# A change to a kernel

A Trainium2 kernel in raw Bass for eight cores. Each change is traced through the code before it is run; then its result is given, and at the end why.

## The inputs

From the reference program:

~~~python
D_MODEL = 1024
BATCH = 1
SEQ = 1024
DEPTH = 1
PLE_DIM = 256
EPS = 1e-6
RG_WIDTH = 512
RG_BLOCKS = 8
RG_BLOCK_DIM = RG_WIDTH // RG_BLOCKS
RG_CONV = 4
RG_C = 8.0
FOX_HEADS = 8
FOX_HEAD_DIM = 64
FOX_WIDTH = FOX_HEADS * FOX_HEAD_DIM
FOX_QBLOCK = 128
FOX_F_BIAS = 3.0
ML_HEADS = 4
ML_HEAD_DIM = 128
ML_WIDTH = ML_HEADS * ML_HEAD_DIM
ML_CHUNK = 128
ML_F_BIAS = 3.0
MIX_WIDTH = RG_WIDTH + FOX_WIDTH + ML_WIDTH
IN_SIZES = (RG_WIDTH, RG_WIDTH,
            FOX_WIDTH, FOX_WIDTH, FOX_WIDTH, FOX_HEADS, FOX_WIDTH,
            ML_WIDTH, ML_WIDTH, ML_WIDTH, ML_HEADS, ML_HEADS, ML_WIDTH, ML_WIDTH)
IN_WIDTH = sum(IN_SIZES)
kernel_name = "hybrid_rglru_fox_mlstm_parallel_heads"
_drawn_inputs = setup_inputs
def setup_inputs(seed: int = 0) -> dict:
    key = jax.random.key(seed)
    ks = jax.random.split(key, 20)
    def nrm(k, shape, scale):
        return scale * jax.random.normal(k, shape, jnp.float32)
    u = jax.random.uniform(ks[10], (DEPTH, RG_WIDTH), jnp.float32, minval=0.9, maxval=0.999)
    a0 = u ** (1.0 / RG_C)
    rg_lambda = jnp.log(a0) - jnp.log1p(-a0)
    return {
        "x": nrm(ks[0], (BATCH, SEQ, D_MODEL), 1.0),
        "p": nrm(ks[1], (DEPTH, BATCH, SEQ, PLE_DIM), 1.0),
        "norm_g": 1.0 + nrm(ks[2], (DEPTH, D_MODEL), 0.02),
        "w_in": nrm(ks[3], (DEPTH, D_MODEL, IN_WIDTH), D_MODEL ** -0.5),
        "rg_conv_w": nrm(ks[4], (DEPTH, RG_CONV, RG_WIDTH), RG_CONV ** -0.5),
        "rg_conv_b": nrm(ks[5], (DEPTH, RG_WIDTH), 0.01),
        "rg_wa": nrm(ks[6], (DEPTH, RG_BLOCKS, RG_BLOCK_DIM, RG_BLOCK_DIM), RG_BLOCK_DIM ** -0.5),
        "rg_ba": nrm(ks[7], (DEPTH, RG_WIDTH), 0.01),
        "rg_wx": nrm(ks[8], (DEPTH, RG_BLOCKS, RG_BLOCK_DIM, RG_BLOCK_DIM), RG_BLOCK_DIM ** -0.5),
        "rg_bx": nrm(ks[9], (DEPTH, RG_WIDTH), 0.01),
        "rg_lambda": rg_lambda,
        "fox_b_f": FOX_F_BIAS + nrm(ks[11], (DEPTH, FOX_HEADS), 0.5),
        "fox_q_g": 1.0 + nrm(ks[12], (DEPTH, FOX_HEAD_DIM), 0.02),
        "fox_k_g": 1.0 + nrm(ks[13], (DEPTH, FOX_HEAD_DIM), 0.02),
        "ml_b_i": nrm(ks[14], (DEPTH, ML_HEADS), 0.5),
        "ml_b_f": ML_F_BIAS + nrm(ks[15], (DEPTH, ML_HEADS), 0.5),
        "w_out": nrm(ks[16], (DEPTH, MIX_WIDTH, D_MODEL), (MIX_WIDTH ** -0.5) * ((2 * DEPTH) ** -0.5)),
        "ple_norm_g": 1.0 + nrm(ks[17], (DEPTH, D_MODEL), 0.02),
        "w_ple_gate": nrm(ks[18], (DEPTH, D_MODEL, D_MODEL), D_MODEL ** -0.5),
        "w_ple": nrm(ks[19], (DEPTH, PLE_DIM, D_MODEL), 0.5 * PLE_DIM ** -0.5),
    }
def setup_inputs(seed=0):
    import zlib
    import numpy as np
    out = dict(_drawn_inputs(seed))
    spreads = {}
    factors = {'rg_conv_b': 4.632,
     'rg_ba': 64.0,
     'rg_bx': 64.0,
     'fox_b_f': 25.064,
     'fox_q_g': 8.0,
     'fox_k_g': 8.0,
     'ml_b_f': 21.477,
     'ple_norm_g': 64.0}
    for name, (base, spread) in spreads.items():
        noise = np.random.default_rng([zlib.crc32(name.encode()), seed]).standard_normal(out[name].shape)
        drawn = base * np.exp(spread * noise) if base else spread * noise
        out[name] = __import__('jax').numpy.asarray(drawn.astype(out[name].dtype))
    for name, factor in factors.items():
        out[name] = (out[name] * factor).astype(out[name].dtype)
    return out
~~~

## The kernel

This version passes the check below. Parts that the changes do not touch are left out, as marked.

~~~python
from contextlib import ExitStack
import concourse.bass as bass
from concourse import mybir
ALU = mybir.AluOpType
ACT = mybir.ActivationFunctionType
AX_X = mybir.AxisListType.X
F32 = mybir.dt.float32
FR = mybir.dt.float32r
CORES = 8
P = 128
S = 1024
D = 1024
KD = D // P
HALF = 512
NB = S // P
OWN = NB - 1
OWN0 = OWN * P
PLE = 256
KP = PLE // P
EPS = 1e-6
KB = 1024
BIG = 1e30
RG_T = 4
RG_C = 8.0
FOX_H, FOX_D = 8, 64
FOX_R = FOX_D + 1
ML_H = 4
CH = 128
CV = CH + 2
NG = 16
ALL_GROUPS = ("fox_v", "rg_x", "ml_a", "ml_b", "fox_k")
OWN_GROUPS = ("ml_q", "fox_q", "ml_o", "ml_gate", "rg_gate", "fox_gate")
RING, OWN_RING = 10, 4
N_MAIN = KD * len(ALL_GROUPS)
TAIL = [("in", 5, k) for k in range(KD)] + [("ple", h, k) for h in range(2) for k in range(KP)]
TAIL += [("w_out", r, h) for r in (8, 9, 10, 11, 0, 1, 2, 3, 4, 5) for h in range(2)]
TAIL += [("w_out", r, h) for h in range(2) for r in (6, 7)]
N_TAIL = len(TAIL)
TAIL += [("w_gate", r, h) for r in range(4, 8) for h in range(2)]
TAIL_LAST = {KD - 1: 1, KD + KP - 1: 2, KD + 2 * KP - 1: 3}
T_GATE = N_MAIN + len(TAIL) - 8
AHEAD = 5
LATE = [("w_gate", r, h) for r in range(4) for h in range(2)]
OWN_STEPS = [("in", g, k) for g in range(5) for k in range(KD)]
O_RG = 4 * KD
BESIDE = [("own", O_RG + j) for j in range(4)] + [("tail", j) for j in range(4)]
BESIDE += [("own", O_RG + 4), ("tail", 4), ("own", O_RG + 5), ("own", O_RG + 6), ("tail", 5), ("own", O_RG + 7), ("tail", 6),
           ("tail", 7)]
BESIDE += [("tail", n) for n in range(KD, N_TAIL)]
N_BESIDE = len(BESIDE) - 4
H_ORDER = [i // 2 + KD // 2 * (i % 2) for i in range(KD)]
OWN_LAST = {KD * g + KD - 1: g + 1 for g in range(5)}
OWN_AT = {
    1: {24 + 4 * i: i for i in range(KD)},
    2: {7 + 3 * i: 8 + i for i in range(KD)},
    3: {},
    4: {**{1 + 3 * i: 16 + i for i in range(KD)}, **{28 + 2 * i: 24 + i for i in range(KD)}},
}
SCORES_AT = (7, 10, 13, 16, 19, 22, 25, 28)
C_NG, C_PG, C_CW, C_CB, C_BA, C_BX, C_LAM, C_QG, C_KG, C_TINY, C_EPS, C_VP = 0, 8, 16, 32, 36, 40, 44, 48, 49, 50, 51, 52
N_PRM = 60
G_BIAS, G_VALID, G_PAD, G_KEEP = 0, 16, 24, 32
N_GC = 96
RD, RA = 12, 14
MD = 8
GD_RAW, GD_LOGS, GD_WEIGHTS, GD_MAXIMA, N_GD = 4, 8, 22, 26, 32
def bc(ap, n):
    return ap.unsqueeze(2).broadcast_to([ap.shape[0], ap.shape[1], n])
def bc1(ap, n):
    return ap.unsqueeze(1).broadcast_to([ap.shape[0], n, ap.shape[1]])
def chunks(group, first=0, end=KD):
    return range(KD * group + first, KD * group + end)
def main_freed(n):
    g, k = divmod(n, KD)
    if n >= N_MAIN:
        i = n - N_MAIN
        return ("last", TAIL_LAST[i]) if i in TAIL_LAST else ("tail", i + 1 - sum(1 for j in TAIL_LAST if j < i))
    if g == 0:
        return ("unit", KD) if k == KD - 1 else ("step", k + 1)
    if g == 1:
        return ("unit", KD + k + 1) if k % 2 else ("step", KD - 1 + k // 2 + 1)
    return ("unit", KD * (g + 1)) if k == KD - 1 else ("step", KD - 1 + RG_T + (KD - 1) * (g - 2) + k + 1)
def own_freed(j):
    if j in OWN_LAST:
        return "unit", OWN_LAST[j]
    return "step", j + 1 - sum(1 for i in OWN_LAST if i < j)
def load_order():
    order = [("main", n) for n in range(KD, RING)] + [("own", j) for j in range(OWN_RING)]
    order += [("main", n + RING) for n in range(KD)]
    for g in range(1, len(ALL_GROUPS)):
        for i in range(NB * KD):
            unit, k = divmod(i, KD)
            if g == 1 and unit % 2 and k in (3, 7):
                order.append(("main", KD + unit - 1 + k // 4 + RING))
            if g > 1 and unit == NB - 1:
                order.append(("main", KD * g + k + RING))
            if i in OWN_AT[g]:
                order.append(("own", OWN_AT[g][i] + OWN_RING))
    for i, (kind, n) in enumerate(BESIDE):
        if i == SCORES_AT[-1]:
            order += [("late", n) for n in range(len(LATE))]
        order.append(("main", N_MAIN + n + RING) if kind == "tail" else ("own", n + OWN_RING))
    order += [("main", N_MAIN + n + RING) for n in range(N_TAIL, len(TAIL))]
    return [(kind, n) for kind, n in order if n < {"main": N_MAIN + len(TAIL), "own": len(OWN_STEPS), "late": len(LATE)}[kind]]
def hybrid(nc, io):
    ctx = ExitStack()
    with ctx:
        BASE = 16512
        top = nc.sbuf_usable_end
        ctx.enter_context(nc.sbuf_tensor("arena", [P, (top - BASE - 96) // 4], F32))
        def at(name, shape, dt, off):
            size = 4
            for n in shape[1:]:
                size *= n
            assert BASE + off + size <= top, (name, off, size)
            return nc.alloc_sbuf_tensor_at(name, shape, dt, offset=BASE + off)
        def sem(name):
            return ctx.enter_context(nc.semaphore(name))
        xh = at("xh", [P, KD, S], FR, 0)
        xl = at("xl", [P, KD, S], FR, 32 * KB)
        o = 64 * KB
        main_h = [at(f"main_h{i}", [P, HALF], FR, o + 4 * KB * i) for i in range(RING)]
        main_l = [at(f"main_l{i}", [P, HALF], FR, o + 4 * KB * i + 2 * KB) for i in range(RING)]
        main_raw = [at(f"main_raw{i}", [P, HALF], F32, o + 4 * KB * i + 2 * KB) for i in range(RING)]
        o += 4 * KB * RING
        own_h = [at(f"own_h{i}", [P, HALF], FR, o + 4 * KB * i) for i in range(OWN_RING)]
        own_l = [at(f"own_l{i}", [P, HALF], FR, o + 4 * KB * i + 2 * KB) for i in range(OWN_RING)]
        own_raw = [at(f"own_raw{i}", [P, HALF], F32, o + 4 * KB * i + 2 * KB) for i in range(OWN_RING)]
        o += 4 * KB * OWN_RING
        RK = o
        xraw = [at(f"xraw{n}", [P, HALF], F32, RK + 2 * KB * n) for n in range(2 * KD)]
        zx = [at(f"zx{c}", [P, S], F32, RK + 4 * KB * c) for c in range(3)]
        xc = [at(f"xc{i}", [P, S], F32, RK + (12 + 4 * i) * KB) for i in range(2)]
        ra = at("ra", [P, S], F32, RK + 20 * KB)
        ri = at("ri", [P, S], F32, RK + 24 * KB)
        wad = at("wad", [P, 2, RG_T, P], F32, RK + 28 * KB)
        keys = at("keys", [FOX_R, FOX_H, S], F32, RK)
# ... lines 138 to 140 left out
        RV = RK + 32 * KB
# ... lines 142 to 147 left out
        RB = RV + 16 * KB
# ... lines 149 to 220 left out
        pS = ctx.enter_context(nc.psum_tensor("pS", [P, 2 * HALF], F32))
        pA0, pA1, pO, pT, pC, pV = [ctx.enter_context(nc.psum_tensor(n, [P, HALF], F32))
                                    for n in ("pA0", "pA1", "pO", "pT", "pC", "pV")]
        pA = [pA0, pA1]
        FOX_K_BANK = [(pA0, pA1, pV)[b % 3] for b in range(NB)]
        V_BANK = [pA0[:, :], pA1[:, :], pO[:, :], pT[:, :], pC[:, :], pV[:, :], pS[:, 0:HALF], pS[:, HALF:]]
# ... lines 227 to 268 left out
        def source(what):
            kind, n = what
            if kind == "main" and n < N_MAIN:
                return io["w_all"][n // KD, (n % KD) * P:(n % KD + 1) * P, :]
            if kind == "own":
                name, a, b = OWN_STEPS[n]
            else:
                name, a, b = TAIL[n - N_MAIN] if kind == "main" else LATE[n]
            if name == "in":
                return io["w_own"][a, b * P:(b + 1) * P, :]
# ... lines 279 to 281 left out
        def slot(what):
            kind, n = what
            if kind == "late":
                return late_h[n], late_l[n]
            return (main_h[n % RING], main_l[n % RING]) if kind == "main" else (own_h[n % OWN_RING], own_l[n % OWN_RING])
        @block.sync
        def _(sp):
            def load(kind, n):
                if kind == "main":
                    if n >= RING:
                        count, value = main_freed(n - RING)
                        sp.wait_ge({"unit": s_mu, "step": s_ms, "last": s_tu, "tail": s_ts}[count], value)
                    sp.dma_start(main_raw[n % RING][:, :], source((kind, n))).then_inc(l_main[n % RING], 16)
                elif kind == "own":
# ... lines 296 to 346 left out
        def _(pe):
            mm = nc.tensor.matmul
            tp = nc.tensor.transpose
            def step(bank, st_h, st_l, mv_h, mv_l, first, last):
                mm(bank, st_h, mv_h, start=first, stop=False)
                mm(bank, st_h, mv_l, start=False, stop=False)
                return mm(bank, st_l, mv_h, start=False, stop=last)
            def half(h):
                return slice(h * HALF, (h + 1) * HALF)
# ... lines 356 to 385 left out
            def beside(i):
                kind, n = BESIDE[i]
                if kind == "own":
                    own(n)
                    return
                pe.wait_ge(s_msp, N_MAIN + n + 1)
                hi, lo = slot(("main", N_MAIN + n))
                name, a, b = TAIL[n]
                if name == "in":
# ... lines 395 to 471 left out
            def gate_columns():
                pe.wait_ge(s_gx, 2)
                for b in range(NB):
                    last = mm(pV[:, 2 * NG * b:2 * NG * (b + 1)], gx[:, b * P:(b + 1) * P], ident[0:96, 0:2 * NG], start=True, stop=True)
                last.then_inc(s_gt, 1)
            def gate_sums():
                pe.wait_ge(s_gd, GD_LOGS)
                logs = gf[:, :, :].rearrange("p c b -> p (c b)")
                mm(pV[:, 0:64], tri, logs[:, 0:64], start=True, stop=False)
                mm(pV[:, 0:64], ones, gi[:, :, :].rearrange("p c b -> p (c b)"), start=False, stop=True)
                mm(pV[:, 64:96], tri, logs[:, 64:96], start=True, stop=True)
                mm(pV[:, 96:128], ones, logs[:, 64:96], start=True, stop=True).then_inc(s_gs, 1)
            def gate_maxima():
                pe.wait_ge(s_gd, GD_WEIGHTS)
                tp(pV[0:96, 128:256], mxw[:, 0:96], ident)
                tp(pV[0:96, 256:384], mxw[:, ML_H:96 + ML_H], ident).then_inc(s_gs, 1)
            def gate_spread():
                pe.wait_ge(s_gd, GD_MAXIMA)
                pe.wait_ge(s_rr, 2)
                mm(pT[:, :], ones[0:ML_H, :], tsp[0:ML_H, :, :].rearrange("p h t -> p (h t)"), start=True, stop=True)
                mm(pV[:, 384:388], ones[0:ML_H, :], msp[0:ML_H, :], start=True, stop=True)
                mm(pV[:, 388:392], peak[0:ML_H, :], ident[0:ML_H, 0:ML_H], start=True, stop=True).then_inc(s_gb, 1)
            def q_transposes(r):
                pe.wait_ge(s_kn, 1)
                pe.wait_ge(*((s_ins, 1) if r == 0 else (s_qs, 1)))
                for i in range(4):
                    last = tp(pT[0:FOX_R, i * P:(i + 1) * P], kn[0][:, 4 * r + i, :], ident)
                last.then_inc(s_qt, 1)
            def four_transposes(src, after, count):
                for wait in after:
                    pe.wait_ge(*wait)
                for i in range(4):
                    last = tp(pT[:, i * P:(i + 1) * P], src[:, i * P:(i + 1) * P], ident)
                last.then_inc(count, 1)
# ... lines 506 to 547 left out
            def own_k_transposes(q, after):
                pe.wait_ge(s_mk, NB * q + 1)
                pe.wait_ge(*after)
                for i in range(2):
                    last = tp(pT[:, i * P:(i + 1) * P], kw[0][:, i, :], ident)
                last.then_inc(s_okt, 1)
            def own_scores(q, after):
                pe.wait_ge(s_kTs, q + 1)
                pe.wait_ge(*after)
                for i in range(2):
                    last = mm(pT[:, i * P:(i + 1) * P], own_kT[:, i, :], ml_qT[:, 2 * q + i, :], start=True, stop=True)
                last.then_inc(s_osc, 1)
            def own_part(q, after):
                pe.wait_ge(s_oe, q + 1)
                pe.wait_ge(s_mv, NB * q + 1)
                pe.wait_ge(*after)
                for i in range(2):
                    last = mm(pT[:, i * CV:(i + 1) * CV], own_kT[:, i, :], vt[0][:, i, :], start=True, stop=True)
                last.then_inc(s_oin, 1)
# ... lines 567 to 581 left out
            def inter(q, after):
                pe.wait_ge(s_mc, q + 1)
                pe.wait_ge(*after)
                for i in range(2):
                    last = mm(pT[:, i * CV:(i + 1) * CV], ml_qT[:, 2 * q + i, :], ml_c[:, i, :], start=True, stop=True)
                last.then_inc(s_ix, 1)
            def ml_y_transposes():
                pe.wait_ge(s_md, 2 * MD)
                for i in range(ML_H):
                    last = tp(pT[:, i * P:(i + 1) * P], ml_n[:, i, 0:CH], ident)
                last.then_inc(s_yt, 1)
            def rg_gate_transposes():
                pe.wait_ge(s_og, 3)
                pe.wait_ge(s_kn, NB + 1)
                for i in range(4):
                    last = tp(pA0[:, i * P:(i + 1) * P], mg_t[:, i * P:(i + 1) * P], ident)
                last.then_inc(s_rgt, 1)
            def fox_y_transposes(r):
                pe.wait_ge(s_fo, 3 * r + 3)
                if r:
                    pe.wait_ge(s_yl, 3)
                for i in (2 * r, 2 * r + 1):
                    last = tp(pV[:, i * P:(i + 1) * P], fox_o[:, i * P:(i + 1) * P], ident)
                last.then_inc(s_yt, 1)
# ... lines 606 to 695 left out
        def _(act):
            af = nc.scalar.activation
            def half(h):
                return slice(h * HALF, (h + 1) * HALF)
            act.dma_start(prm[:, :], io["prm"]).then_inc(l_prm, 16)
            nc.scalar.preload_act_table_set("natural_log_exp_and_others")
            def main_hi(*chunks):
                for n in chunks:
                    i = n % RING
                    act.wait_ge(l_main[i], 16 * (n // RING + 1))
                    af(main_h[i][:, :], main_raw[i][:, :], ACT.Copy).then_inc(s_mh, 1)
            act.wait_ge(l_prm, 16)
            for k in range(KD):
                for h in range(2):
# ... lines 710 to 713 left out
                    if h == 0:
                        main_hi(k)
                if k == 2:
                    af(pre[:, 4:8], prm[:, C_LAM:C_LAM + 4], ACT.Abs).then_inc(s_pe, 1)
# ... lines 718 to 729 left out
            act.wait_ge(s_row, 2)
            main_hi(*range(KD, KD + 5))
            def values(b):
                act.wait_ge(s_mu, b + 1)
                af(vals[:, b, :], V_BANK[b], ACT.Identity, scale=rstd[:, b:b + 1]).then_inc(s_vs, 1)
# ... lines 735 to 741 left out
            def rg_conv(c):
                if c > 1:
                    act.wait_ge(s_rd, RD * (c - 2) + 11)
                for h in range(2):
                    act.wait_ge(s_zx, 2 * c + h + 1)
                    af(xc[c % 2][:, half(h)], zx[c % 3][:, half(h)], ACT.Identity, bias=prm[:, C_CB + c:C_CB + c + 1],
                       scale=prm[:, C_CW + 12 + c:C_CW + 13 + c]).then_inc(s_ci, 1)
            def rg_sigmoids(c):
                for h in range(2):
                    for gate, (to, bias) in enumerate(((ra, C_BA), (ri, C_BX))):
                        act.wait_ge(s_rgp, 4 * c + 2 * h + gate + 1)
                        if c == 0 and h == 0 and gate == 0:
                            act.wait_ge(s_pd, 2)
                        if c and h == 0 and gate == 0:
                            act.wait_ge(s_rd, RD * (c - 1) + 11)
                        af(to[:, half(h)], pS[:, half(gate)], ACT.Tanh, bias=prm[:, bias + c:bias + c + 1], scale=0.5)\
                            .then_inc(s_ra, 1)
            def rg_decays(c):
                if c == 0:
                    act.wait_ge(s_pd, 15)
                for h in range(2):
                    act.wait_ge(s_rd, RD * c + 1 + 2 * h)
                    af(zx[c % 3][:, half(h)], ra[:, half(h)], ACT.Tanh, scale=pre[:, 24 + c:25 + c]).then_inc(s_ra, 1)
                for h in range(2):
                    act.wait_ge(s_ra, RA * c + 5 + h)
                    af(ra[:, half(h)], ra[:, half(h)], ACT.Exp, scale=pre[:, 28 + c:29 + c]).then_inc(s_ra, 1)
            def rg_logs(c):
                nc.scalar.preload_act_table_set("natural_log_exp_and_others")
                for h in range(2):
                    act.wait_ge(s_rd, RD * c + 2 + 2 * h)
                    act.wait_ge(s_ra, RA * c + 5 + h)
                    af(ri[:, half(h)], zx[c % 3][:, half(h)], ACT.Ln, bias=prm[:, C_TINY:C_TINY + 1], scale=2.0)\
                        .then_inc(s_ra, 1)
                    act.wait_ge(s_ra, RA * c + 9 + 2 * h)
                    af(zx[c % 3][:, half(h)], zx[c % 3][:, half(h)], ACT.Ln, bias=cst[:, 3, 0:1]).then_inc(s_ra, 1)
            def rg_roots(c):
                for h in range(2):
                    act.wait_ge(s_rd, RD * c + 6 + h)
                    af(ri[:, half(h)], ri[:, half(h)], ACT.Exp, scale=0.5).then_inc(s_ra, 1)
            rg_conv(0)
            main_hi(*range(KD + 5, KD + 10))
            for h, bank in enumerate((pC, pV)):
                act.wait_ge(s_g, h + 1)
# ... lines 785 to 795 left out
            rg_conv(1)
            rg_roots(0)
            main_hi(*range(KD + 10, KD + 13))
            rg_sigmoids(1)
            rg_decays(1)
            main_hi(KD + 13)
            rg_conv(2)
            main_hi(KD + 14)
            rg_logs(1)
            act.wait_ge(s_gd, N_GD)
            af(w_inter[:, :], wi[:, :], ACT.Exp)
            af(den_floor[:, :], df[:, :], ACT.Exp)
            af(col_w[:, :, :], lw[:, :, 0:OWN], ACT.Exp).then_inc(s_gc, 1)
            act.wait_ge(s_eb, 1)
            for h in range(ML_H):
                af(ml_e[:, h, :], ml_e[:, h, :], ACT.Exp, bias=lw[:, h, OWN:NB], scale=-1.0).then_inc(s_ea, 1)
            main_hi(KD + 15)
            rg_roots(1)
            act.wait_ge(s_ou, 1)
            act.wait_ge(s_gt, 1)
            af(tok[:, :], pO[:, :], ACT.Identity, scale=r_own).then_inc(s_ot, 1)
            def squares(bank, count, value, n):
                act.wait_ge(count, value)
                if n:
                    act.wait_ge(s_kq, 2 * n - 1)
                af(sq[:, :], bank[:, :], ACT.Square).then_inc(s_sq, 1)
            def inverse_roots(n):
                rs = hs[:, 2 * (n % 2) + 1, :]
                act.wait_ge(s_kq, 2 * n + 2)
                if n > 1:
                    act.wait_ge(s_kn, n - 1)
                af(rs, hs[:, 2 * (n % 2), :], ACT.Ln).then_inc(s_kr, 1)
                act.wait_ge(s_kr, 2 * n + 1)
                af(rs, rs, ACT.Exp, scale=-0.5).then_inc(s_kr, 1)
            def gate_parts(done, bank, value, tanh):
                act.wait_ge(*done)
                af(value[:, :], bank[:, :], ACT.Identity, scale=r_own).then_inc(s_ot, 1)
                af(tanh[:, :], bank[:, :], ACT.Tanh, scale=half_r[:, OWN:OWN + 1]).then_inc(s_ot, 1)
            def queries_out(r):
                act.wait_ge(s_qt, r + 1)
                act.wait_ge(s_pd, 15)
                af(qT[0:FOX_R, 4 * r:4 * r + 4, :].rearrange("p h t -> p (h t)"), pT[0:FOX_R, :], ACT.Identity,
                   scale=pre[0:FOX_R, 0:1]).then_inc(s_qs, 1)
            def keys_out(b):
                act.wait_ge(s_kt, 2 * b + 1)
                if b == 0:
                    act.wait_ge(s_rd, RD * RG_T)
                af(keys[:, 0:4, b * P:(b + 1) * P], pS[0:FOX_R, 0:HALF].rearrange("p (h t) -> p h t", t=P), ACT.Copy)\
                    .then_inc(s_ka, 1)
            def ml_values(q, unit):
                act.wait_ge(s_mu, (2 + q) * NB + unit + 1)
                if unit == 2:
                    act.wait_ge(s_oin, q + 1)
                elif unit > 2 or q:
                    act.wait_ge(s_st, OWN * q + unit - 2 if unit > 2 else OWN - 1 + unit)
                else:
                    act.wait_ge(s_vo, 1)
                b = OWN if unit == 0 else unit - 1
                af(vt[unit % 2][:, :, 0:CH], pA[unit % 2][:, 2 * CH:].rearrange("p (h e) -> p h e", e=CH), ACT.Identity,
                   scale=rstd[:, b:b + 1]).then_inc(s_mv, 1)
            def probabilities(h):
                act.wait_ge(s_nm, h + 1)
                act.wait_ge(*((s_pt, 2 * h) if h else (s_kt, 2 * NB)))
                af(probs[:, :], pS[:, :], ACT.Exp, bias=fox_max[:, h:h + 1], accum_out=fox_den[:, h:h + 1])\
                    .then_inc(s_ex, 1)
            def probs_out(h):
                act.wait_ge(s_pt, 2 * h + 2)
                if h:
                    act.wait_ge(s_av, h)
                af(probsT[:, 4:8, :].rearrange("p j t -> p (j t)"), pC[:, :], ACT.Copy).then_inc(s_p1, 1)
            def own_keys_out(q):
                act.wait_ge(s_okt, q + 1)
                af(own_kT[:, :, :].rearrange("p h t -> p (h t)"), pT[:, 0:2 * CH], ACT.Copy).then_inc(s_kTs, 1)
            def own_part_out(q):
                act.wait_ge(s_oin, q + 1)
                af(ml_n[:, 2 * q:2 * q + 2, :].rearrange("p h e -> p (h e)"), pT[:, 0:2 * CV], ACT.Copy).then_inc(s_ins, 1)
            def state_out(q):
                act.wait_ge(s_st, OWN * (q + 1))
                if q:
                    act.wait_ge(s_ix, 1)
                af(ml_c[:, :, :].rearrange("p h e -> p (h e)"), pC[:, 0:2 * CV], ACT.Copy).then_inc(s_mc, 1)
            def y_out(wait, to, bank):
                act.wait_ge(*wait)
                af(to.rearrange("p e t -> p (e t)"), bank, ACT.Copy).then_inc(s_yh, 1)
            act.wait_ge(s_mqt, 1)
            af(ml_qT[:, :, :].rearrange("p h t -> p (h t)"), pT[:, :], ACT.Copy).then_inc(s_tr, 1)
            ml_values(0, 0)
            own_keys_out(0)
            ml_values(0, 1)
            rg_sigmoids(2)
            rg_decays(2)
            own_part_out(0)
            ml_values(0, 2)
            rg_conv(3)
            rg_logs(2)
            rg_roots(2)
            squares(pO, s_ou, 2, 0)
            inverse_roots(0)
            ml_values(0, 3)
            rg_sigmoids(3)
            rg_decays(3)
            ml_values(0, 4)
            queries_out(0)
            rg_logs(3)
            queries_out(1)
            ml_values(0, 5)
            rg_roots(3)
            main_hi(*chunks(3, 0, 2))
            ml_values(0, 6)
            main_hi(*chunks(3, 2, 6))
            ml_values(0, 7)
            main_hi(*chunks(3, 6))
            state_out(0)
            ml_values(1, 0)
            own_keys_out(1)
            ml_values(1, 1)
            own_part_out(1)
            for unit in range(2, NB - 1):
                ml_values(1, unit)
            main_hi(*chunks(4, 0, 6))
            ml_values(1, NB - 1)
            main_hi(*chunks(4, 6))
            state_out(1)
            for b in range(NB):
                if b == NB - 1:
                    main_hi(*range(N_MAIN + 2, N_MAIN + AHEAD))
                if b == 6:
                    act.wait_ge(s_ou, 4)
                    af(mg_t[:, :], pO[:, :], ACT.Tanh, scale=half_r[:, OWN:OWN + 1]).then_inc(s_ot, 1)
                    nc.scalar.preload_act_table_set("natural_log_exp_and_others")
                squares(FOX_K_BANK[b], s_mu, 4 * NB + b + 1, b + 1)
                inverse_roots(b + 1)
                if b:
                    keys_out(b - 1)
                if b == 2:
                    act.wait_ge(s_ou, 3)
                    af(ml_og[:, :], pO[:, :], ACT.Tanh, scale=half_r[:, OWN:OWN + 1]).then_inc(s_ot, 1)
                    nc.scalar.preload_act_table_set("natural_log_exp_and_others")
                if b == 4:
                    act.wait_ge(s_st, 2 * OWN)
                    act.dma_start(pT_raw[:, :, :], io["pT"].rearrange("(k q) t -> q k t", q=P)).then_inc(l_pT, 16)
                if b == 5:
                    act.wait_ge(l_pT, 16)
                    af(pT_h[:, :, :], pT_raw[:, :, :], ACT.Copy).then_inc(s_pTh, 1)
                    main_hi(N_MAIN, N_MAIN + 1)
            def ple_out(h):
                act.wait_ge(s_tu, 2 + h)
                af(ple[h][:, :], pO[:, :], ACT.Copy).then_inc(s_ple, 1)
            for i in range(N_BESIDE):
                if i == 18:
                    ple_out(0)
                if BESIDE[i][0] == "tail":
                    main_hi(N_MAIN + BESIDE[i][1] + AHEAD)
                if i == 3:
                    keys_out(NB - 1)
                if i == 5:
                    y_out((s_yt, 1), yh[2][:, :, :], pT[:, :])
                if i == 14:
                    act.wait_ge(s_og, 2)
                    gate_parts((s_ou, 5), pO, mg_t, fox_o)
                if i == 16:
                    act.wait_ge(s_og, 3)
                    gate_parts((s_tu, 1), pA1, fox_g, fox_o)
                if i == 20:
                    ple_out(1)
                if i == 22:
                    y_out((s_yr, 1), yh[0][:, :, :], y_rg[:, :, :].rearrange("p e t -> p (e t)"))
                if i == 26:
                    for h in range(2):
                        act.dma_start(x_own[h][:, :], io["x"][OWN, :, half(h)]).then_inc(l_xo, 16)
                if i == 30:
                    y_out((s_yt, 2), yh[1][:, 0:2, :], pV[:, 0:2 * P])
                if i == 38:
                    y_out((s_yt, 3), yh[1][:, 2:4, :], pV[:, 2 * P:])
                for h in range(FOX_H):
                    if i == SCORES_AT[h] + 3:
                        probs_out(h)
                    if i == SCORES_AT[h]:
                        probabilities(h)
            def late_hi(*chunks):
                for n in chunks:
                    act.wait_ge(l_late[n], 16)
                    af(late_h[n][:, :], late_raw[n][:, :], ACT.Copy).then_inc(s_lh, 1)
            late_hi(0, 1, 2)
            nc.scalar.preload_act_table_set("natural_log_exp_and_others")
            late_hi(3, 4, 5, 6, 7)
            main_hi(T_GATE + 1)
            for n, k in enumerate(H_ORDER):
                act.wait_ge(s_ht, n % 2 + 1)
                if n > 1:
                    act.wait_ge(s_hl, n - 1)
                if n == 4:
                    act.wait_ge(s_h, 2)
                    af(th[:, :], ht[:, :], ACT.Square, accum_out=fin[:, 0:1]).then_inc(s_hq, 1)
                if n == 2:
                    main_hi(*range(T_GATE + 2, T_GATE + 4))
                if n == 6:
                    main_hi(*range(T_GATE + 4, T_GATE + 5))
                af(hT_h[:, k, :], (pT, pC)[k // 4][:, (k % 4) * P:(k % 4 + 1) * P], ACT.Identity,
                   scale=prm[:, C_PG + k:C_PG + k + 1]).then_inc(s_hh, 1)
            main_hi(*range(T_GATE + 5, T_GATE + KD))
            act.wait_ge(s_hq, 1)
            act.wait_ge(s_hr, 1)
            af(fin[:, 2:3], fin[:, 1:2], ACT.Ln).then_inc(s_hs, 1)
            act.wait_ge(s_hs, 1)
            af(fin[:, 3:4], fin[:, 2:3], ACT.Exp, scale=-0.5).then_inc(s_hs, 1)
            act.wait_ge(s_hs, 2)
            nc.scalar.preload_act_table_set("exp_and_others")
            for h in range(2):
                act.wait_ge(s_gp, h + 1)
                af(th[:, half(h)], pS[:, half(h)], ACT.Tanh, scale=fin[:, 3:4]).then_inc(s_th, 1)
        @block.vector
        def _(dve):
            v = nc.vector
            stt = v.scalar_tensor_tensor
            def half(h):
                return slice(h * HALF, (h + 1) * HALF)
            v.memset(mxw[:, :], 0.0).then_inc(s_mi, 1)
            v.memset(zr[0:ML_H, :], 0.0).then_inc(s_init, 1)
            for i in range(2):
                last = v.memset(vt[i][:, :, CH:], 1.0)
            last.then_inc(s_vo, 1)
            def main_lo(*chunks):
                for n in chunks:
                    i = n % RING
                    dve.wait_ge(s_mh, n + 1)
                    v.tensor_tensor(main_l[i][:, :], main_raw[i][:, :], main_h[i][:, :], ALU.subtract).then_inc(s_msp, 1)
            steps = [0]
            def small(ins):
                steps[0] += 1
                ins.then_inc(s_pd, 1)
                dve.wait_ge(s_pd, steps[0])
            t = [pre[:, 4 * i + 4:4 * i + 8] for i in range(6)]
            dve.wait_ge(l_prm, 16)
            for k in range(KD):
                for h in range(2):
                    n = 2 * k + h
                    dve.wait_ge(s_xh, n + 1)
                    stt(xl[:, k, half(h)], xraw[n][:, :], prm[:, C_NG + k:C_NG + k + 1], xh[:, k, half(h)], ALU.mult,
                        ALU.subtract).then_inc(s_xl, 1)
                    if h == 0:
                        main_lo(k)
                if k == 2:
                    dve.wait_ge(s_pe, 2)
                    small(v.tensor_scalar(t[1], t[0], 1.0, None, ALU.add))
                    small(v.tensor_scalar(prm[:, C_BA:C_BA + 8], prm[:, C_BA:C_BA + 8], 0.5, None, ALU.mult))
                if k == 4:
                    dve.wait_ge(s_pe, 3)
                    small(v.tensor_scalar(t[1], t[1], -1.0, None, ALU.add))
# ... lines 1045 to 1068 left out
            dve.wait_ge(s_cl, 6)
            main_lo(*range(KD, KD + 5))
            def rg_input(u):
                c, h = divmod(u, 2)
                dve.wait_ge(s_mu, NB + u + 1)
                dve.wait_ge(s_rr, h + 1)
                v.tensor_tensor(zx[c % 3][:, half(h)], pA[h][:, :], rstd_row[:, half(h)], ALU.mult).then_inc(s_zx, 1)
            def rg_conv(c, h):
                dve.wait_ge(s_ci, 2 * c + 1 + h)
                for j in range(1, 4):
                    if j > 1:
                        dve.wait_ge(s_cv, 6 * c + 3 * h + j - 1)
                    lo, hi = (j, HALF) if h == 0 else (HALF, S)
                    tap = C_CW + 4 * (3 - j) + c
                    stt(xc[c % 2][:, lo:hi], zx[c % 3][:, lo - j:hi - j], prm[:, tap:tap + 1], xc[c % 2][:, lo:hi],
                        ALU.mult, ALU.add).then_inc(s_cv, 1)
            def rg_gate(c):
                for h in range(2):
                    dve.wait_ge(s_ra, RA * c + 1 + 2 * h)
                    v.tensor_scalar(ra[:, half(h)], ra[:, half(h)], -1.0, 1.0, ALU.max, ALU.add)\
                        .then_inc(s_rd, 1)
                    dve.wait_ge(s_ra, RA * c + 2 + 2 * h)
                    stt(xc[c % 2][:, half(h)], ri[:, half(h)], 1.0, xc[c % 2][:, half(h)], ALU.add, ALU.mult)\
                        .then_inc(s_rd, 1)
            def rg_starts(c):
                dve.wait_ge(s_ra, RA * c + 8)
                starts = ra[:, :].rearrange("p (b t) -> p b t", t=P)[:, :, 0]
                v.tensor_tensor(starts, starts, prm[:, C_VP:C_VP + NB], ALU.mult).then_inc(s_rd, 1)
            def rg_quotients(c):
                for h in range(2):
                    dve.wait_ge(s_ra, RA * c + 10 + 2 * h)
                    v.tensor_tensor(ri[:, half(h)], ri[:, half(h)], zx[c % 3][:, half(h)], ALU.subtract).then_inc(s_rd, 1)
            def rg_scan(c):
                for h in range(2):
                    dve.wait_ge(s_ra, RA * c + 13 + h)
                    x_c = xc[c % 2][:, half(h)]
                    stt(x_c, x_c, 0.5, ri[:, half(h)], ALU.mult, ALU.mult).then_inc(s_rd, 1)
                    dve.wait_ge(s_rd, RD * c + 8 + 2 * h)
                    z = zx[c % 3]
                    v.tensor_tensor_scan(z[:, half(h)], ra[:, half(h)], x_c, z[:, HALF - 1:HALF] if h else 0.0,
                                         ALU.mult, ALU.add).then_inc(s_rd, 1)
                dve.wait_ge(s_rd, RD * c + 11)
                v.tensor_copy(y_rg[:, c, :], zx[c % 3][:, OWN0:]).then_inc(s_rd, 1)
            gd = [0]
            def gate(ins):
                gd[0] += 1
                ins.then_inc(s_gd, 1)
                dve.wait_ge(s_gd, gd[0])
# ... lines 1117 to 1169 left out
            def col_weights():
                dve.wait_ge(s_gc, 1)
                v.tensor_tensor(col_kw[:, :, :], col_w[:, :, :], bc1(rk_scale[:, 0:OWN], ML_H), ALU.mult)
                dve.wait_ge(s_ea, ML_H)
                v.tensor_tensor(ml_e[:, :, :], ml_e[:, :, :], bc1(tri, ML_H), ALU.mult).then_inc(s_ed, 1)
# ... lines 1175 to 1177 left out
            rg_conv(0, 1)
            main_lo(*range(KD + 5, KD + 10))
            gates_raw()
            rg_gate(0)
# ... lines 1182 to 1191 left out
            rg_conv(1, 1)
            main_lo(*range(KD + 10, KD + 13))
            rg_input(5)
            rg_gate(1)
            rg_starts(1)
            gates_exponents()
            main_lo(KD + 13)
            rg_input(6)
            rg_conv(2, 0)
            main_lo(KD + 14)
            rg_quotients(1)
            rg_input(7)
            main_lo(KD + 15)
            rg_scan(1)
            col_weights()
            rg_conv(2, 1)
            def normalise(n, bank, eps):
                ss, rs = hs[:, 2 * (n % 2), :], hs[:, 2 * (n % 2) + 1, :]
                dve.wait_ge(s_sq, n + 1)
                v.tensor_reduce(ss, sq[:, :].rearrange("p (h d) -> p h d", d=FOX_D), AX_X, ALU.add).then_inc(s_kq, 1)
                dve.wait_ge(s_kq, 2 * n + 1)
                v.tensor_scalar(ss, ss, 1.0 / FOX_D, eps, ALU.mult, ALU.add).then_inc(s_kq, 1)
                if n == 0:
                    v.memset(kn[0][:, :, FOX_D:], 1.0)
                else:
                    if n > 1:
                        dve.wait_ge(*((s_qt, 2) if n == 2 else (s_kt, 2 * n - 4)))
                    v.tensor_copy(kn[n % 2][:, :, FOX_D], col_c[:, n - 1, :])
                dve.wait_ge(s_kr, 2 * n + 2)
                v.tensor_tensor(kn[n % 2][:, :, 0:FOX_D], bank[:, :].rearrange("p (h d) -> p h d", d=FOX_D),
                                bc(rs, FOX_D), ALU.mult).then_inc(s_kn, 1)
            def ml_keys(q, unit):
                dve.wait_ge(s_mv, NB * q + unit + 1)
                to, bank = kw[unit % 2], pA[unit % 2]
                if unit == 2:
                    dve.wait_ge(s_okt, q + 1)
                elif unit > 2:
                    dve.wait_ge(s_st, OWN * q + unit - 2)
                elif q:
                    dve.wait_ge(s_st, OWN - 1 + unit)
                if unit == 0:
                    v.tensor_scalar(to[:, :, :].rearrange("p h d -> p (h d)"), bank[:, 0:2 * CH],
                                    rk_scale[:, OWN:OWN + 1], None, ALU.mult).then_inc(s_mk, 1)
                    return
                for i in range(2):
                    w = col_kw[:, 2 * q + i, unit - 1:unit]
                    last = v.tensor_scalar(to[:, i, :], bank[:, i * CH:(i + 1) * CH], w, None, ALU.mult)
                last.then_inc(s_mk, 1)
            def keys_out(b):
                dve.wait_ge(s_kt, 2 * b + 2)
                v.tensor_copy(keys[:, 4:8, b * P:(b + 1) * P], pS[0:FOX_R, HALF:].rearrange("p (h t) -> p h t", t=P))\
                    .then_inc(s_kd, 1)
            def maxima(h):
                m = fox_max[:, h:h + 1]
                dve.wait_ge(s_sc, h + 1)
                v.tensor_reduce(m, pS[:, :], AX_X, ALU.max).then_inc(s_mx, 1)
                dve.wait_ge(s_mx, h + 1)
                v.tensor_scalar(m, m, -1.0, None, ALU.mult).then_inc(s_nm, 1)
            def probs_out(h):
                dve.wait_ge(s_pt, 2 * h + 1)
                if h:
                    dve.wait_ge(s_av, h)
                v.tensor_copy(probsT[:, 0:4, :].rearrange("p j t -> p (j t)"), pT[:, :]).then_inc(s_p0, 1)
            def weight_scores(q):
                dve.wait_ge(s_osc, q + 1)
                dve.wait_ge(s_ed, 1)
                v.tensor_tensor(own_kT[:, :, :], pT[:, 0:2 * P].rearrange("p (h t) -> p h t", t=P),
                                ml_e[:, 2 * q:2 * q + 2, :], ALU.mult).then_inc(s_oe, 1)
            def y_low(n, to, bank, high):
                dve.wait_ge(s_yh, n + 1)
                v.tensor_tensor(to.rearrange("p e t -> p (e t)"), bank, high.rearrange("p e t -> p (e t)"), ALU.subtract)\
                    .then_inc(s_yl, 1)
            def ml_sum(q):
                dve.wait_ge(s_ix, q + 1)
                dve.wait_ge(s_ins, q + 1)
                for i in range(2):
                    hh = 2 * q + i
                    stt(ml_n[:, hh, :], pT[:, i * CV:(i + 1) * CV], w_inter[:, hh:hh + 1], ml_n[:, hh, :], ALU.mult,
                        ALU.add).then_inc(s_md, 1)
            def ml_out(q):
                d = ml_den[:, 2 * q:2 * q + 2]
                n = ml_n[:, 2 * q:2 * q + 2, CH]
                dve.wait_ge(s_md, 4)
                stt(d, n, -1.0, n, ALU.mult, ALU.max).then_inc(s_md, 1)
                dve.wait_ge(s_md, 4 + 6 * q + 1)
                v.tensor_tensor(d, d, den_floor[:, 2 * q:2 * q + 2], ALU.max).then_inc(s_md, 1)
                dve.wait_ge(s_md, 4 + 6 * q + 2)
                v.reciprocal(d, d).then_inc(s_md, 1)
                dve.wait_ge(s_md, 4 + 6 * q + 3)
                v.tensor_scalar(d, d, quarter_r[:, OWN:OWN + 1], None, ALU.mult).then_inc(s_md, 1)
                dve.wait_ge(s_md, 4 + 6 * q + 4)
                dve.wait_ge(s_og, 2)
                for i in range(2):
                    hh = 2 * q + i
                    stt(ml_n[:, hh, 0:CH], ml_n[:, hh, 0:CH], ml_den[:, hh:hh + 1], ml_og[:, hh * CH:(hh + 1) * CH],
                        ALU.mult, ALU.mult).then_inc(s_md, 1)
            ml_keys(0, 0)
            weight_scores(0)
            ml_keys(0, 1)
            rg_gate(2)
            rg_starts(2)
            ml_keys(0, 2)
            rg_conv(3, 0)
            rg_conv(3, 1)
            rg_quotients(2)
            rg_scan(2)
            normalise(0, pO, eps_r[:, OWN:OWN + 1])
            ml_keys(0, 3)
            rg_gate(3)
            rg_starts(3)
            ml_keys(0, 4)
            ml_keys(0, 5)
            rg_quotients(3)
            main_lo(*chunks(3, 0, 2))
            ml_keys(0, 6)
            rg_scan(3)
            main_lo(*chunks(3, 2, 6))
            ml_keys(0, 7)
            main_lo(*chunks(3, 6))
            ml_sum(0)
            ml_keys(1, 0)
            ml_keys(1, 1)
            weight_scores(1)
            for unit in range(2, NB - 1):
                ml_keys(1, unit)
            main_lo(*chunks(4, 0, 6))
            ml_keys(1, NB - 1)
            main_lo(*chunks(4, 6))
            for b in range(NB):
                if b == 6:
                    dve.wait_ge(s_ot, 3)
                    stt(mg_t[:, :], mg_t[:, :], 1.0, pO[:, :], ALU.add, ALU.mult).then_inc(s_og, 1)
                    dve.wait_ge(s_og, 1)
                    stt(ml_og[:, :], ml_og[:, :], 1.0, mg_t[:, :], ALU.add, ALU.mult).then_inc(s_og, 1)
                normalise(b + 1, FOX_K_BANK[b], eps_r[:, b:b + 1])
                if b:
                    keys_out(b - 1)
                if b == 2:
                    ml_sum(1)
                if b == 6:
                    ml_out(0)
                if b == NB - 1:
                    ml_out(1)
                    main_lo(*range(N_MAIN + 2, N_MAIN + AHEAD))
                if b == 6:
                    dve.wait_ge(s_pTh, 1)
                    v.tensor_tensor(pT_l[:, :, :], pT_raw[:, :, :], pT_h[:, :, :], ALU.subtract).then_inc(s_pTl, 1)
                    main_lo(N_MAIN, N_MAIN + 1)
            def fox_out(r):
                heads, cols = slice(4 * r, 4 * r + 4), slice(2 * P * r, 2 * P * r + 2 * P)
                dve.wait_ge(s_ex, 4 * r + 4)
                v.reciprocal(fox_den[:, heads], fox_den[:, heads]).then_inc(s_fo, 1)
                dve.wait_ge(s_fo, 3 * r + 1)
                dve.wait_ge(s_av, 4 * r + 4)
                v.tensor_tensor(fox_o[:, cols].rearrange("p (h d) -> p h d", d=FOX_D), (pV, pO)[r][:, 0:2 * P].rearrange(
                    "p (h d) -> p h d", d=FOX_D), bc(fox_den[:, heads], FOX_D), ALU.mult).then_inc(s_fo, 1)
                dve.wait_ge(s_fo, 3 * r + 2)
                stt(fox_o[:, cols], fox_o[:, cols], 0.5, fox_g[:, cols], ALU.mult, ALU.mult).then_inc(s_fo, 1)
            for i in range(N_BESIDE):
                if BESIDE[i][0] == "tail":
                    main_lo(N_MAIN + BESIDE[i][1] + AHEAD)
                if i == 3:
                    keys_out(NB - 1)
                if i == 6:
                    y_low(0, yl[2][:, :, :], pT[:, :], yh[2][:, :, :])
                if i == 15:
                    dve.wait_ge(s_ot, 5)
                    stt(mg_t[:, :], fox_o[:, :], 1.0, mg_t[:, :], ALU.add, ALU.mult).then_inc(s_og, 1)
                if i == 17:
                    y_flat = y_rg[:, :, :].rearrange("p c t -> p (c t)")
                    dve.wait_ge(s_rgt, 1)
                    stt(y_flat, y_flat, 0.5, pA0[:, :], ALU.mult, ALU.mult).then_inc(s_yr, 1)
                    dve.wait_ge(s_ot, 7)
                    stt(fox_g[:, :], fox_o[:, :], 1.0, fox_g[:, :], ALU.add, ALU.mult).then_inc(s_og, 1)
                if i == 23:
                    y_low(1, yl[0][:, :, :], y_rg[:, :, :].rearrange("p e t -> p (e t)"), yh[0][:, :, :])
                if i == 26:
                    dve.wait_ge(s_og, 4)
                    fox_out(0)
                if i == 31:
                    y_low(2, yl[1][:, 0:2, :], pV[:, 0:2 * P], yh[1][:, 0:2, :])
                if i == 35:
                    fox_out(1)
                if i == 39:
                    y_low(3, yl[1][:, 2:4, :], pV[:, 2 * P:], yh[1][:, 2:4, :])
                for h in range(FOX_H):
                    if i == SCORES_AT[h] + 3:
                        probs_out(h)
                    if i == SCORES_AT[h]:
                        maxima(h)
            dve.wait_ge(l_xo, 32)
            for h in range(2):
                dve.wait_ge(s_wo, h + 1)
                v.tensor_tensor(ht[:, half(h)], pA[h][:, :], x_own[h][:, :], ALU.add).then_inc(s_h, 1)
            main_lo(T_GATE + 1)
            for n, k in enumerate(H_ORDER):
                if n == 2:
                    main_lo(*range(T_GATE + 2, T_GATE + 4))
                if n == 6:
                    dve.wait_ge(s_hq, 1)
                    v.tensor_scalar(fin[:, 1:2], fin[:, 0:1], 4.0 / D, 4.0 * EPS, ALU.mult, ALU.add).then_inc(s_hr, 1)
                    main_lo(*range(T_GATE + 4, T_GATE + 5))
                dve.wait_ge(s_hh, n + 1)
                stt(hT_l[:, k, :], (pT, pC)[k // 4][:, (k % 4) * P:(k % 4 + 1) * P], prm[:, C_PG + k:C_PG + k + 1],
                    hT_h[:, k, :], ALU.mult, ALU.subtract).then_inc(s_hl, 1)
            main_lo(*range(T_GATE + 5, T_GATE + KD))
            dve.wait_ge(s_ple, 2)
            for h in range(2):
                dve.wait_ge(s_th, h + 1)
                stt(th[:, half(h)], th[:, half(h)], 1.0, ple[h][:, :], ALU.add, ALU.mult).then_inc(s_fin, 1)
                dve.wait_ge(s_fin, 2 * h + 1)
                stt(ht[:, half(h)], th[:, half(h)], 0.5, ht[:, half(h)], ALU.mult, ALU.add).then_inc(s_fin, 1)
def build_program(bacc):
    nc = bacc("TRN2", target_bir_lowering=False, num_devices=CORES)
    shapes = {"xT": [D, S], "x": [NB, P, D], "gc": [P, N_GC], "pT": [PLE, P], "prm": [P, N_PRM], "cst": [P, 4, P],
              "wad": [P, 2, RG_T, P], "w_gates": [P, KD, NG], "w_all": [len(ALL_GROUPS), D, HALF],
              "w_own": [len(OWN_GROUPS), D, HALF], "w_out": [12 * P, D], "w_gate": [D, D], "w_ple": [PLE, D]}
    io = {name: nc.dram_tensor(f"in_{name}", shape, F32, kind="ExternalInput").ap() for name, shape in shapes.items()}
    io["out"] = nc.dram_tensor("out", [P, D], F32, kind="ExternalOutput").ap()
    hybrid(nc, io)
    return nc
def kernel(x, p, norm_g, w_in, rg_conv_w, rg_conv_b, rg_wa, rg_ba, rg_wx, rg_bx, rg_lambda, fox_b_f, fox_q_g, fox_k_g,
           ml_b_i, ml_b_f, w_out, ple_norm_g, w_ple_gate, w_ple):
    import numpy as np
    from concourse.bacc import Bacc
    from concourse.bass_utils import run_bass_kernel_spmd
    f32 = np.float32
    put = np.ascontiguousarray
    w = np.asarray(w_in)[0]
    sizes = {"rx": 512, "rg": 512, "fq": 512, "fk": 512, "fv": 512, "ff": 8, "fg": 512, "mq": 512, "mk": 512, "mv": 512,
             "mi": 4, "mf": 4, "mo": 512, "mg": 512}
    begin = dict(zip(sizes, np.cumsum([0] + list(sizes.values()))))
    col = {n: w[:, begin[n]:begin[n] + sizes[n]] for n in sizes}
    pair = [np.concatenate([col["mk"][:, c:c + 256], col["mv"][:, c:c + 256]], axis=1) for c in (0, 256)]
    rx = col["rx"].reshape(2, KD // 2, P, RG_T, P).transpose(3, 0, 2, 1, 4).reshape(D, HALF)
    w_all = put(np.stack([col["fv"], rx, pair[0], pair[1], col["fk"]]))
    w_own = put(np.stack([col[n] for n in ("mq", "fq", "mo", "mg", "rg", "fg")]))
    w_gates = np.concatenate([col["ff"], col["mf"], col["mi"]], axis=1)
    gate_bias = np.concatenate([np.asarray(a)[0] for a in (fox_b_f, ml_b_f, ml_b_i)])
    w_gates = put(w_gates.reshape(KD, P, NG).transpose(1, 0, 2))
    def columns(a):
        return np.asarray(a).reshape(-1, P).T
    def head(a):
        out = np.zeros((P, 1), f32)
        out[:FOX_D, 0] = np.asarray(a)[0]
        return out
    fixed = [columns(norm_g), columns(ple_norm_g), columns(np.asarray(rg_conv_w)[0]), columns(rg_conv_b), columns(rg_ba),
             columns(rg_bx), columns(rg_lambda), head(fox_q_g), head(fox_k_g), np.full((P, 1), 2e-18), np.full((P, 1), EPS, f32)]
    wad = np.zeros((P, 2, RG_T, P), f32)
    for gate, blocks in enumerate((rg_wa, rg_wx)):
        for n in range(8):
            rows = slice(64 * (n % 2), 64 * (n % 2) + 64)
            wad[rows, gate, n // 2, rows] = np.asarray(blocks)[0, n]
    i = np.arange(P)
    cst = np.stack([np.eye(P), np.where(i[None, :] <= i[:, None], 0.0, -BIG), i[:, None] <= i[None, :],
                    np.ones((P, P))], axis=1).astype(f32)
    xs, ps = np.asarray(x)[0], np.asarray(p)[0, 0]
    ins = []
    for c in range(CORES):
# ... lines 1451 to 1455 left out
        before = np.zeros((P, NB), f32)
# ... lines 1457 to 1459 left out
        gc = np.tile(np.concatenate([gate_bias, valid, (valid - 1.0) * BIG, keep.ravel()]).astype(f32), (P, 1))
# ... lines 1461 to 1469 left out
~~~

## The check

Each version is built for the chip and then run in the instruction-level simulator with its race detector on. The run must end, and the outputs must be finite and agree with the reference within bounds. A version can fail by a data race, a semaphore race, a deadlock, NaN or inf, wrong values, a read of memory that it has not written, or a refusal by the build. The simulator fills memory that was never written with NaN and refuses most reads of bytes that still belong to an earlier tile.

## Change 1, to the kernel above

~~~diff
--- before.py
+++ after.py
@@ -39,7 +39,8 @@
 TAIL += [("w_gate", r, h) for r in range(4, 8) for h in range(2)]
 TAIL_LAST = {KD - 1: 1, KD + KP - 1: 2, KD + 2 * KP - 1: 3}
 T_GATE = N_MAIN + len(TAIL) - 8
-AHEAD = 5
+SPLIT_AT = {2: 2, 3: 3, 5: 4, 6: 5, 8: 6, 9: 7}
+SPLIT_AT.update({n + 3: n for n in range(KD, N_TAIL + 1)})
 LATE = [("w_gate", r, h) for r in range(4) for h in range(2)]
 OWN_STEPS = [("in", g, k) for g in range(5) for k in range(KD)]
 O_RG = 4 * KD
@@ -888,13 +889,13 @@
             ml_values(0, 2)
             rg_conv(3)
             rg_logs(2)
+            ml_values(0, 3)
             rg_roots(2)
             squares(pO, s_ou, 2, 0)
             inverse_roots(0)
-            ml_values(0, 3)
+            ml_values(0, 4)
             rg_sigmoids(3)
             rg_decays(3)
-            ml_values(0, 4)
             queries_out(0)
             rg_logs(3)
             queries_out(1)
@@ -917,8 +918,6 @@
             main_hi(*chunks(4, 6))
             state_out(1)
             for b in range(NB):
-                if b == NB - 1:
-                    main_hi(*range(N_MAIN + 2, N_MAIN + AHEAD))
                 if b == 6:
                     act.wait_ge(s_ou, 4)
                     af(mg_t[:, :], pO[:, :], ACT.Tanh, scale=half_r[:, OWN:OWN + 1]).then_inc(s_ot, 1)
@@ -944,9 +943,9 @@
             for i in range(N_BESIDE):
                 if i == 18:
                     ple_out(0)
-                if BESIDE[i][0] == "tail":
-                    main_hi(N_MAIN + BESIDE[i][1] + AHEAD)
-                if i == 3:
+                if i in SPLIT_AT:
+                    main_hi(N_MAIN + SPLIT_AT[i])
+                if i == 0:
                     keys_out(NB - 1)
                 if i == 5:
                     y_out((s_yt, 1), yh[2][:, :, :], pT[:, :])
@@ -1294,12 +1293,12 @@
             rg_conv(3, 0)
             rg_conv(3, 1)
             rg_quotients(2)
+            ml_keys(0, 3)
             rg_scan(2)
             normalise(0, pO, eps_r[:, OWN:OWN + 1])
-            ml_keys(0, 3)
+            ml_keys(0, 4)
             rg_gate(3)
             rg_starts(3)
-            ml_keys(0, 4)
             ml_keys(0, 5)
             rg_quotients(3)
             main_lo(*chunks(3, 0, 2))
@@ -1332,7 +1331,6 @@
                     ml_out(0)
                 if b == NB - 1:
                     ml_out(1)
-                    main_lo(*range(N_MAIN + 2, N_MAIN + AHEAD))
                 if b == 6:
                     dve.wait_ge(s_pTh, 1)
                     v.tensor_tensor(pT_l[:, :, :], pT_raw[:, :, :], pT_h[:, :, :], ALU.subtract).then_inc(s_pTl, 1)
@@ -1348,9 +1346,9 @@
                 dve.wait_ge(s_fo, 3 * r + 2)
                 stt(fox_o[:, cols], fox_o[:, cols], 0.5, fox_g[:, cols], ALU.mult, ALU.mult).then_inc(s_fo, 1)
             for i in range(N_BESIDE):
-                if BESIDE[i][0] == "tail":
-                    main_lo(N_MAIN + BESIDE[i][1] + AHEAD)
-                if i == 3:
+                if i in SPLIT_AT:
+                    main_lo(N_MAIN + SPLIT_AT[i])
+                if i == 0:
                     keys_out(NB - 1)
                 if i == 6:
                     y_low(0, yl[2][:, :, :], pT[:, :], yh[2][:, :, :])
~~~

### Trace

1. The hunks, in order.
 - Constants: `AHEAD` is deleted. `SPLIT_AT` maps a beside index to the tail chunk split there.
 - Scalar queue, group 2: `ml_values(0, 3)` moves ahead of `rg_roots(2)`, and `ml_values(0, 4)` ahead of `rg_sigmoids(3)`. Touched: pA0/pA1, `vt`, s_mu, s_st, s_mv.
 - Scalar, key loop: `main_hi` of tail 2..4 at b == 7 is removed.
 - Scalar, beside loop: splits are keyed by `SPLIT_AT`, and `keys_out(7)` moves from i == 3 to i == 0. Touched: ring slots, s_mh, pS, `keys`, s_ka.
 - Vector, group 2: `ml_keys(0, 3)` moves ahead of `rg_scan(2)`, and `ml_keys(0, 4)` ahead of `rg_gate(3)`. Touched: `kw`, pA, s_mk.
 - Vector, key loop and beside loop: the same two edits for `main_lo` (s_msp) and `keys_out` (s_kd).

2. Does the new map split every chunk once and in order? `N_TAIL` is 8 + 4 + 20 + 4 = 36 and `N_MAIN` is 40. `BESIDE` holds own steps at 0..3, tail 0..3 at 4..7, own at 8, tail 4 at 9, own at 10 and 11, tail 5 at 12, own at 13, tail 6 and 7 at 14 and 15, then tail n at n + 8. Its length is 44, so `N_BESIDE` is 40. The old loop reached tail 31 at i = 39 and split tail 36. The new map gives 2:2, 3:3, 5:4, 6:5, 8:6, 9:7, then 11:8 to 39:36. With tails 0 and 1 split at b == 5 (Scalar) and b == 6 (Vector), the chunks are 0..36, each once and rising. `T_GATE` is 40 + 44 - 8 = 76, tail 36, and `main_hi(T_GATE + 1)` continues. So s_mh and s_msp keep their meaning.

3. Is a chunk split before use? Tail 2 is split at 2 and used at 6; tail 3 at 3 and 7; tail 4 at 5 and 9; tail 5 at 6 and 12; tail 6 at 8 and 14; tail 7 at 9 and 15; tail 8 at 11 and 16; tail 36 at 39, its use coming after. PE also waits `pe.wait_ge(s_msp, N_MAIN + n + 1)`. From tail 11 on the index equals the old one (old: tail 11 when tail 6 runs, i = 14; new: 11 + 3). Only tails 2..10 are later.

4. Can a ring slot be overwritten? Chunk 42 lies in slot 2. `main_hi` waits `l_main[i]` for 16*(42//10 + 1) = 80, and the load waits `main_freed(32)`. `main_lo` waits s_mh 43, then rewrites the raw bytes as `main_l`. These waits travel with the calls, so moving them leaves no bare access.

5. Could the late splits close a cycle? `keys_out(7)` waits s_kt 15 on Scalar and 16 on Vector, and now stands before the split of tail 2. PE needs tail 2 at beside 6. The calls of `k_transposes` are left out. Before i = 3 the old beside loop held no other Scalar or Vector work, so the move within it passes nothing; only tails 2..4, formerly at b == 7, now come after it. This closes if the last key transposes are issued before beside 6, which the old Scalar place at 3 suggests but the lines do not show.

6. `y_out((s_yt, 1), ...)` at i = 5 now precedes tail 5, used at 12. The transposes it awaits fill pT, which `probs_out(0)` at i = 10 reads refilled with probabilities, so they belong before that refill. `probabilities(0)` at 7 precedes tail 6, used at 14. `probs_out(0)` at 10 precedes tail 8, used at 16. For head 3 (index 16), `probs_out` at 19 is followed by tail 17 at 20, used at 25: a distance of nine from the head's index, and 16 - 7 is also nine. The early heads therefore get no tighter distance than the unchanged later ones. This assumes a regular PE schedule, whose calls are left out.

7. Do the moved values and keys overwrite live tiles? `ml_values(0, 3)` writes `vt[1]` after s_mu 20 and s_st 1; unit 1 was the last user of that tile and the first state step. `ml_values(0, 4)` writes `vt[0]` after s_mu 21 and s_st 2, unit 2's state. `ml_keys(0, 3)` waits s_mv 4 and s_st 1 for `kw[1]`; `ml_keys(0, 4)` waits s_mv 5 and s_st 2 for `kw[0]`. Scalar's read of a pA bank is counted in s_mv before Vector reads that bank, so the two readers do not meet there. The Trainium skill's PSUM page makes even two readers on one bank and quadrant a collision, and the s_mv wait excludes it.

8. Do Scalar and Vector deadlock in the new order? Scalar: `rg_logs(2)`, values 3, `rg_roots(2)`, squares, inverse roots, values 4, `rg_sigmoids(3)`. Vector: `rg_quotients(2)`, keys 3, `rg_scan(2)`, normalise 0, keys 4, `rg_gate(3)`. Quotients need the logs only. Keys 3 needs values 3. Roots need s_rd 30 and 31 from the quotients. The scan needs the roots. `squares` needs s_ou 2. `inverse_roots(0)` needs s_kq 2 from normalise, whose last step needs s_kr 2. Values 4 follows; keys 4 needs it. `rg_sigmoids(3)` needs s_rd 35 from `rg_scan(2)`, and `rg_gate(3)` needs the sigmoids. Every edge points forward.

9. Does PE close a cycle with values 4? `rg_sigmoids` reads the same two pS banks for both halves, so the second half's gate matmuls of c = 3 must await the first half's tanh. If PE issued both halves before completing unit 4, Scalar would wait for s_mu 21 while PE waited for a tanh queued behind it. The placement of `rg_gates` among the units is left out (phase, state, rg_gates). The old order only shows that these matmuls come before whatever needs values 4, first of all the reuse of pA0 by unit 6. For the second half, a position in unit 5 fits the new order; one before the end of unit 4 does not. No printed line shows the failing position, so this stays a risk.

10. Does unit 3 have the same problem? Values 3 needs s_mu 20. What it passes, `rg_roots(2)` through `inverse_roots(0)`, feeds PE through the query transposes (s_kn 1). The query own steps sit at `7 + 3 * i`, the last at 28, inside unit 3 (24..31). Normalise needs that last step, so query transposes before the end of unit 3 would have had only three steps of room; an early wait there is unlikely.

11. Operands and tables: no new operand arises. `rg_logs` asks for the log/exp set before values 3. Values use Identity, and the Trainium skill's ScalarE page puts the cheap filler functions, copy and identity among them, in every set. `Exp` in `rg_roots(2)` keeps its set.

12. Weighing: counts, slots, tiles and the Scalar/Vector order all close on printed waits. The riskiest new access is `ml_values(0, 4)`, held by s_mu 21 and s_st 2. Its bytes are safe; what remains is a possible hang if the c = 3 gate matmuls precede the end of unit 4, and a smaller one around `keys_out(7)`. The forecast is a pass, with deadlock as the likeliest alternative.

Verdict before the run: it passes the check (chance of passing: 68 in 100).

### Result

The version passed the check.

## Why change 1 passed

A near version deadlocked:

~~~text
DeadlockException: Deadlock detected!
simulate(): machine quiescent with 31 timeline(s) still parked — deadlock:
  core 0 I-1510: parked on SemWait { wait: SyncWait { sync_type: semaphore, id: 229, ant_name: Some("k_normalised"), wait_mode: sem_ge_imm, wait_value: Some(1), wait_reg: None }, receive_overhead_ns: 12 }
  core 0 I-3049: parked on SemWait { wait: SyncWait { sync_type: semaphore, id: 225, ant_name: Some("rg_dve"), wait_mode: sem_ge_imm, wait_value: Some(37), wait_reg: None }, receive_overhead_ns: 8 }
[cut]
~~~

From that version to this one:

~~~diff
--- before.py
+++ after.py
@@ -893,8 +893,8 @@
             rg_roots(2)
             squares(pO, s_ou, 2, 0)
+            inverse_roots(0)
+            ml_values(0, 4)
             rg_sigmoids(3)
             rg_decays(3)
-            inverse_roots(0)
-            ml_values(0, 4)
             queries_out(0)
             rg_logs(3)
@@ -1297,7 +1297,7 @@
             rg_scan(2)
             normalise(0, pO, eps_r[:, OWN:OWN + 1])
+            ml_keys(0, 4)
             rg_gate(3)
             rg_starts(3)
-            ml_keys(0, 4)
             ml_keys(0, 5)
             rg_quotients(3)
~~~

The easiest place to break is the Scalar and Vector order around the query normalisation. Vector runs `normalise(0, pO, ...)` before `rg_gate(3)`, and normalise stops at `dve.wait_ge(s_kr, 2 * n + 2)`, value 2, until Scalar's `inverse_roots(0)` has run. Scalar's `rg_decays(3)` starts with `act.wait_ge(s_rd, RD * c + 1 + 2 * h)`, which is 12 * 3 + 1 = 37, the first increment of `rg_gate(3)`. So `inverse_roots(0)` must stand ahead of `rg_decays(3)`, as it does here.

The near version put it behind. Scalar stopped at 37, Vector at s_kr 2, and neither could release the other. Vector's park line is not in the printed part, but its place follows: to reach 37 Scalar had passed `squares` and the s_rd 35 wait of `rg_sigmoids(3)`, so every earlier wait of normalise could be met. The diff also moves values 4 and keys 4, but their place in the near version, behind `rg_decays(3)` and `rg_starts(3)`, is the one they have in the kernel before the change, which passes. The message fits: I-3049 waits for `rg_dve` 37, a value that among the printed waits only `rg_decays(3)` uses. I-1510 waits for `k_normalised` 1, which fits the `pe.wait_ge(s_kn, 1)` in `q_transposes`, starved by the unfinished normalise; the other printed wait for that value, in `inverse_roots(2)`, lies further on in Scalar's queue.

The rule comes from the code: a wait placed on an in-order queue ahead of the instruction that its producer needs closes a cycle. The moved values and keys keep their own waits (s_mu, s_st, s_mv), and each tail chunk is still split once, in order. The pass shows that the left-out PE order also allows the moves in the simulator; no chip run is shown.

The trace in hindsight. The forecast was right. Step 8 decided it: it has normalise needing s_kr 2 and `inverse_roots(0)` placed ahead of `rg_sigmoids(3)`. It stops short of the decisive partner, the wait for s_rd 37 in `rg_decays(3)`, so the near version's cycle was not named, though its conclusion about order holds.

Recounted and right: 44 beside entries, `N_BESIDE` 40, `T_GATE` 76, s_rd 30, 31 and 35, s_mu 20 and 21.

Steps 5, 6, 9 and 10 rested on left-out PE lines. In step 9, "first of all the reuse of pA0 by unit 6" is unsupported, since `state` is not printed. The result settles the open doubts of steps 5 and 9 for the simulator: neither hang occurred.

To carry over. When work is reordered on two in-order queues that feed each other, list every wait in each call being passed, the later calls such as the decays included, and check that no call waits for something its partner can issue only after that call's successor.
